# Reordering of weight-piece splitting on the Scalar and Vector engines within each expert step of the pipelined MoE

A Trainium2 kernel in raw Bass, reviewed for correctness before it was run.

## The reference

~~~python
import math
import jax, jax.numpy as jnp
from jax import lax
import numpy as np
D_MODEL = 1024
BATCH = 1
SEQ = 256
DEPTH = 2
DEC_BATCH = 8
DEC_SEQ = 8
PAST_LEN = 1024
PAGE_SIZE = 128
N_A_LAYERS = DEPTH // 2
N_B_LAYERS = DEPTH - N_A_LAYERS
POOL_WINDOWS = (2, 4, 8, 16)
N_POOL_GROUPS = len(POOL_WINDOWS)
POOL_GROUP_DIM = D_MODEL // N_POOL_GROUPS
POOL_STATE = max(POOL_WINDOWS) - 1
N_HEADS = 16
HEAD_DIM = D_MODEL // N_HEADS
N_KV_HEADS = 4
HEADS_PER_KV = N_HEADS // N_KV_HEADS
CMP_BLOCK = 32
CMP_STRIDE = 16
CMP_HIDDEN = 2 * HEAD_DIM
SEL_BLOCK = 64
N_SEL = 16
WINDOW = 512
Q_BLOCK = 128
SEL_Q_BLOCK = 64
N_PAGED_SLOTS = 4
ROPE_THETA = 10000.0
SCALE = HEAD_DIM ** -0.5
N_GROUPS = 4
EXPERTS_PER_GROUP = 4
N_EXPERTS = N_GROUPS * EXPERTS_PER_GROUP
D_EXPERT = 512
TOP_K_INNER = 2
EPS = 1e-6
NEG = -1e30
TINY = 1e-30
BIG = 1e4
kernel_name = 'yoco_pool_nsa_hmoe_step'
def rms_norm(x, g):
    xf = x.astype(jnp.float32)
    y = xf * lax.rsqrt(jnp.mean(xf * xf, axis=-1, keepdims=True) + EPS) * g.astype(jnp.float32)
    return y.astype(x.dtype)
def rope(x, pos):
    half = HEAD_DIM // 2
    inv = 1.0 / (ROPE_THETA ** (jnp.arange(half, dtype=jnp.float32) * (2.0 / HEAD_DIM)))
    ang = pos.astype(jnp.float32)[:, None] * inv[None, :]
    c = jnp.cos(ang)[None, :, None, :]
    s = jnp.sin(ang)[None, :, None, :]
    xf = x.astype(jnp.float32)
    x1, x2 = xf[..., :half], xf[..., half:]
    return jnp.concatenate([x1 * c - x2 * s, x2 * c + x1 * s], axis=-1).astype(x.dtype)
def masked_softmax(s, mask):
    s = jnp.where(mask, s.astype(jnp.float32), NEG)
    m = jnp.max(s, axis=-1, keepdims=True)
    p = jnp.where(mask, jnp.exp(s - m), 0.0)
    return p / jnp.maximum(jnp.sum(p, axis=-1, keepdims=True), TINY)
def pool_mix(ext, n_prev, w_pool, scale):
    T = ext.shape[1] - n_prev
    cs = jnp.pad(jnp.cumsum(ext.astype(jnp.float32), axis=1), ((0, 0), (1, 0), (0, 0)))
    end = jnp.arange(T) + (n_prev + 1)
    x_new = ext[:, n_prev:].astype(jnp.float32)
    outs = []
    for g, w in enumerate(POOL_WINDOWS):
        lo, hi = g * POOL_GROUP_DIM, (g + 1) * POOL_GROUP_DIM
        start = jnp.maximum(end - w, 0)
        cnt = (end - start).astype(jnp.float32)[None, :, None]
        mean = (cs[:, end, lo:hi] - cs[:, start, lo:hi]) / cnt
        outs.append(jnp.einsum('btc,cd->btd', (mean - x_new[..., lo:hi]).astype(ext.dtype), w_pool[g]))
    return (jnp.concatenate(outs, axis=-1) * scale).astype(ext.dtype)
def hmoe(xn, r_group, r_expert, w_gu, w_down):
    B, T, D = xn.shape
    x2 = xn.reshape(B * T, D)
    n = x2.shape[0]
    pg = jax.nn.softmax((x2 @ r_group).astype(jnp.float32), axis=-1)
    g_val, g_idx = lax.top_k(pg, 1)
    le = (x2 @ r_expert).astype(jnp.float32).reshape(n, N_GROUPS, EXPERTS_PER_GROUP)
    le_g = le[jnp.arange(n), g_idx[:, 0]]
    pe = jax.nn.softmax(le_g, axis=-1)
    e_val, e_idx = lax.top_k(pe, TOP_K_INNER)
    wts = g_val * (e_val / jnp.sum(e_val, axis=-1, keepdims=True))
    eid = g_idx * EXPERTS_PER_GROUP + e_idx
    comb = jnp.sum(jax.nn.one_hot(eid, N_EXPERTS, dtype=jnp.float32) * wts[..., None], axis=1)
    y = jnp.zeros((n, D), jnp.float32)
    for e in range(N_EXPERTS):
        gu = x2 @ w_gu[e]
        hdn = jax.nn.silu(gu[:, :D_EXPERT]) * gu[:, D_EXPERT:]
        y = y + comb[:, e:e + 1] * (hdn @ w_down[e]).astype(jnp.float32)
    return y.astype(xn.dtype).reshape(B, T, D)
def compress(raw, pe, w1, b1, w2):
    B, L = raw.shape[:2]
    n_chunk = L // CMP_STRIDE
    ratio = CMP_BLOCK // CMP_STRIDE
    nc = n_chunk - ratio + 1
    ch = raw[:, :n_chunk * CMP_STRIDE].reshape(B, n_chunk, CMP_STRIDE, N_KV_HEADS, HEAD_DIM)
    blocks = jnp.concatenate([ch[:, r:r + nc] for r in range(ratio)], axis=2)
    blocks = blocks + pe[None, None, :, None, :]
    flat = blocks.transpose(0, 1, 3, 2, 4).reshape(B, nc, N_KV_HEADS, CMP_BLOCK * HEAD_DIM)
    out = jax.nn.gelu(flat @ w1 + b1) @ w2
    return out.transpose(0, 2, 1, 3)
def sel_block_view(k_full):
    B, L = k_full.shape[:2]
    n_sb = -(-L // SEL_BLOCK)
    kp = jnp.pad(k_full, ((0, 0), (0, n_sb * SEL_BLOCK - L), (0, 0), (0, 0)))
    return kp.reshape(B, n_sb, SEL_BLOCK, N_KV_HEADS, HEAD_DIM).transpose(0, 3, 1, 2, 4).reshape(
        B, N_KV_HEADS, n_sb, SEL_BLOCK * HEAD_DIM)
def build_shared_kv(h, pos, kv_past, win_prev, kv_norm, w_kv, k_norm, cmp_pe, cmp_w1, cmp_b1, cmp_w2):
    B, T, _ = h.shape
    kv = (rms_norm(h, kv_norm) @ w_kv).reshape(B, T, 6, N_KV_HEADS, HEAD_DIM)
    k_sel = rope(rms_norm(kv[:, :, 2], k_norm[1]), pos)
    k_win = rope(rms_norm(kv[:, :, 4], k_norm[2]), pos)
    kv_new = jnp.stack([kv[:, :, 0], kv[:, :, 1], k_sel, kv[:, :, 3]], axis=2)
    win_rows = jnp.stack([k_win, kv[:, :, 5]], axis=2)
    if kv_past is None:
        kv_full = kv_new
    else:
        kv_full = jnp.concatenate([kv_past.astype(kv_new.dtype), kv_new], axis=1)
    ck = rms_norm(compress(kv_full[:, :, 0], cmp_pe[0], cmp_w1[0], cmp_b1[0], cmp_w2[0]), k_norm[0])
    cv = compress(kv_full[:, :, 1], cmp_pe[1], cmp_w1[1], cmp_b1[1], cmp_w2[1])
    cend = jnp.arange(ck.shape[2]) * CMP_STRIDE + (CMP_BLOCK - 1)
    ksb = sel_block_view(kv_full[:, :, 2])
    vsb = sel_block_view(kv_full[:, :, 3])
    if win_prev is None:
        win_new = win_rows[:, -min(WINDOW, T):]
        wk, wv, wpos = win_rows[:, :, 0], win_rows[:, :, 1], None
    else:
        nbuf = win_prev.shape[1]
        wfull = jnp.concatenate([win_prev.astype(win_rows.dtype), win_rows], axis=1)
        win_new = wfull[:, -nbuf:]
        wk, wv = wfull[:, :, 0], wfull[:, :, 1]
        wpos = jnp.concatenate([pos[0] - nbuf + jnp.arange(nbuf), pos])
    return {'ck': ck, 'cv': cv, 'cend': cend, 'ksb': ksb, 'vsb': vsb, 'wk': wk, 'wv': wv,
            'wpos': wpos, 'kv_new': kv_new, 'win_new': win_new}
def select_blocks(p_cmp, qpos, n_sb):
    pg = jnp.sum(p_cmp, axis=2)
    nc = pg.shape[-1]
    offs = jnp.arange(1 - CMP_BLOCK // CMP_STRIDE, SEL_BLOCK // CMP_STRIDE)
    ci = (SEL_BLOCK // CMP_STRIDE) * jnp.arange(n_sb)[:, None] + offs[None, :]
    ok = (ci >= 0) & (ci < nc)
    gathered = jnp.take(pg, jnp.clip(ci, 0, nc - 1), axis=-1)
    score = jnp.sum(jnp.where(ok, gathered, 0.0), axis=-1)
    j = jnp.arange(n_sb)[None, :]
    cur = (qpos // SEL_BLOCK)[:, None]
    selectable = j * SEL_BLOCK <= qpos[:, None]
    forced = (j == 0) | (j == cur) | (j == cur - 1)
    score = jnp.where(selectable, score + jnp.where(forced, BIG, 0.0), -BIG)
    _, idx = lax.top_k(score, min(N_SEL, n_sb))
    return idx
def sel_attend_chunk(q, idx, qpos, ksb, vsb):
    B, G, HP, Tq, _ = q.shape
    k = idx.shape[-1]
    flat = idx.reshape(B, G, Tq * k)
    bi = jnp.arange(B)[:, None, None]
    gi = jnp.arange(G)[None, :, None]
    kg = ksb[bi, gi, flat].reshape(B, G, Tq, k, SEL_BLOCK, HEAD_DIM)
    vg = vsb[bi, gi, flat].reshape(B, G, Tq, k, SEL_BLOCK, HEAD_DIM)
    s = jnp.einsum('bghtd,bgtksd->bghtks', q, kg).astype(jnp.float32) * SCALE
    kpos = idx[..., None] * SEL_BLOCK + jnp.arange(SEL_BLOCK)
    mask = (kpos <= qpos[:, None, None])[:, :, None]
    p = masked_softmax(s.reshape(B, G, HP, Tq, k * SEL_BLOCK), mask.reshape(B, G, 1, Tq, k * SEL_BLOCK))
    p = p.reshape(B, G, HP, Tq, k, SEL_BLOCK).astype(vg.dtype)
    return jnp.einsum('bghtks,bgtksd->bghtd', p, vg)
def sel_attend(q, idx, qpos, ksb, vsb):
    B, G, HP, T, DH = q.shape
    if T <= SEL_Q_BLOCK or T % SEL_Q_BLOCK:
        return sel_attend_chunk(q, idx, qpos, ksb, vsb)
    nq = T // SEL_Q_BLOCK
    qc = q.reshape(B, G, HP, nq, SEL_Q_BLOCK, DH).transpose(3, 0, 1, 2, 4, 5)
    ic = idx.reshape(B, G, nq, SEL_Q_BLOCK, idx.shape[-1]).transpose(2, 0, 1, 3, 4)
    pc = qpos.reshape(nq, SEL_Q_BLOCK)
    out = lax.map(lambda a: sel_attend_chunk(a[0], a[1], a[2], ksb, vsb), (qc, ic, pc))
    return out.transpose(1, 2, 3, 0, 4, 5).reshape(B, G, HP, T, DH)
def window_banded(q, k, v):
    B, G, HP, T, DH = q.shape
    nb = T // Q_BLOCK
    wb = WINDOW // Q_BLOCK
    def bands(x):
        xt = x.transpose(0, 2, 1, 3)
        xp = jnp.pad(xt, ((0, 0), (0, 0), (WINDOW, 0), (0, 0))).reshape(B, G, nb + wb, Q_BLOCK, DH)
        return jnp.concatenate([xp[:, :, w:w + nb] for w in range(wb + 1)], axis=3)
    kb, vb = bands(k), bands(v)
    qb = q.reshape(B, G, HP, nb, Q_BLOCK, DH)
    s = jnp.einsum('bghnqd,bgnkd->bghnqk', qb, kb).astype(jnp.float32) * SCALE
    qpos = jnp.arange(nb)[:, None] * Q_BLOCK + jnp.arange(Q_BLOCK)[None, :]
    kpos = jnp.arange(nb)[:, None] * Q_BLOCK - WINDOW + jnp.arange((wb + 1) * Q_BLOCK)[None, :]
    dq = qpos[:, :, None] - kpos[:, None, :]
    mask = (kpos[:, None, :] >= 0) & (dq >= 0) & (dq < WINDOW)
    p = masked_softmax(s, mask).astype(vb.dtype)
    return jnp.einsum('bghnqk,bgnkd->bghnqd', p, vb).reshape(B, G, HP, T, DH)
def window_buffer(q, qpos, k, v, kpos):
    s = jnp.einsum('bghtd,bkgd->bghtk', q, k).astype(jnp.float32) * SCALE
    dq = qpos[:, None] - kpos[None, :]
    p = masked_softmax(s, (dq >= 0) & (dq < WINDOW)).astype(v.dtype)
    return jnp.einsum('bghtk,bkgd->bghtd', p, v)
def to_groups(a):
    B, T = a.shape[:2]
    return a.reshape(B, T, N_KV_HEADS, HEADS_PER_KV, HEAD_DIM).transpose(0, 2, 3, 1, 4)
def from_groups(a):
    B, T = a.shape[0], a.shape[3]
    return a.transpose(0, 3, 1, 2, 4).reshape(B, T, N_HEADS, HEAD_DIM)
def nsa_mix(xn, qpos, ctx, w_qg, q_norm, w_o):
    B, T, _ = xn.shape
    qg = xn @ w_qg
    q = rms_norm(qg[..., :N_HEADS * HEAD_DIM].reshape(B, T, N_HEADS, HEAD_DIM), q_norm)
    gates = jax.nn.sigmoid(qg[..., N_HEADS * HEAD_DIM:].astype(jnp.float32)).reshape(B, T, 3, N_HEADS)
    qn_g = to_groups(q)
    qr_g = to_groups(rope(q, qpos))
    s = jnp.einsum('bghtd,bgnd->bghtn', qn_g, ctx['ck']).astype(jnp.float32) * SCALE
    p_cmp = masked_softmax(s, ctx['cend'][None, :] <= qpos[:, None])
    o_cmp = jnp.einsum('bghtn,bgnd->bghtd', p_cmp.astype(ctx['cv'].dtype), ctx['cv'])
    idx = select_blocks(p_cmp, qpos, ctx['ksb'].shape[2])
    o_sel = sel_attend(qr_g, idx, qpos, ctx['ksb'], ctx['vsb'])
    if ctx['wpos'] is None:
        o_win = window_banded(qr_g, ctx['wk'], ctx['wv'])
    else:
        o_win = window_buffer(qr_g, qpos, ctx['wk'], ctx['wv'], ctx['wpos'])
    o = (gates[:, :, 0, :, None] * from_groups(o_cmp).astype(jnp.float32)
         + gates[:, :, 1, :, None] * from_groups(o_sel).astype(jnp.float32)
         + gates[:, :, 2, :, None] * from_groups(o_win).astype(jnp.float32))
    return o.astype(xn.dtype).reshape(B, T, N_HEADS * HEAD_DIM) @ w_o
def trunk(x, pos, pool_prev, kv_past, win_prev, params):
    (norm_mix, norm_ffn, pool_w, pool_scale, kv_norm, w_kv, k_norm, cmp_pe, cmp_w1, cmp_b1, cmp_w2,
     w_qg, q_norm, w_o, router_group, router_expert, w_gate_up, w_down) = params
    h = x
    new_pool = []
    ctx = None
    for layer in range(DEPTH):
        if layer < N_A_LAYERS:
            xn = rms_norm(h, norm_mix[layer])
            if pool_prev is None:
                ext, n_prev = xn, 0
            else:
                ext, n_prev = jnp.concatenate([pool_prev[layer].astype(xn.dtype), xn], axis=1), POOL_STATE
            h = h + pool_mix(ext, n_prev, pool_w[layer], pool_scale[layer])
            new_pool.append(ext[:, -POOL_STATE:])
        else:
            if ctx is None:
                ctx = build_shared_kv(h, pos, kv_past, win_prev, kv_norm, w_kv, k_norm,
                                      cmp_pe, cmp_w1, cmp_b1, cmp_w2)
            bi = layer - N_A_LAYERS
            xn = rms_norm(h, norm_mix[layer])
            h = h + nsa_mix(xn, pos, ctx, w_qg[bi], q_norm[bi], w_o[bi])
        h = h + hmoe(rms_norm(h, norm_ffn[layer]), router_group[layer], router_expert[layer],
                     w_gate_up[layer], w_down[layer])
    return h, jnp.stack(new_pool), ctx['kv_new'], ctx['win_new']
def setup_inputs(seed: int = 0) -> dict:
    key = jax.random.key(seed)
    ks = jax.random.split(key, 24)
    f32 = jnp.float32
    def nrm(k, shape, scale):
        return jax.random.normal(k, shape, f32) * scale
    def gain(k, shape):
        return 1.0 + 0.02 * jax.random.normal(k, shape, f32)
    n_pages = PAST_LEN // PAGE_SIZE
    n_pool_pages = (DEC_BATCH * n_pages * 5) // 4
    page_table = jax.random.permutation(ks[4], n_pool_pages)[:DEC_BATCH * n_pages].reshape(
        DEC_BATCH, n_pages).astype(jnp.int32)
    qg_width = N_HEADS * HEAD_DIM + 3 * N_HEADS
    return {
        'x_prompt': nrm(ks[0], (BATCH, SEQ, D_MODEL), 1.0),
        'x_sample': nrm(ks[1], (DEC_BATCH, DEC_SEQ, D_MODEL), 1.0),
        'state_pool': nrm(ks[2], (N_A_LAYERS, DEC_BATCH, POOL_STATE, D_MODEL), 1.0),
        'cache_kv': nrm(ks[3], (n_pool_pages, PAGE_SIZE, N_PAGED_SLOTS, N_KV_HEADS, HEAD_DIM), 1.0),
        'page_table': page_table,
        'state_win': nrm(ks[5], (DEC_BATCH, min(WINDOW, PAST_LEN), 2, N_KV_HEADS, HEAD_DIM), 1.0),
        'norm_mix': gain(ks[6], (DEPTH, D_MODEL)),
        'norm_ffn': gain(ks[7], (DEPTH, D_MODEL)),
        'pool_w': nrm(ks[8], (N_A_LAYERS, N_POOL_GROUPS, POOL_GROUP_DIM, POOL_GROUP_DIM), POOL_GROUP_DIM ** -0.5),
        'pool_scale': gain(ks[9], (N_A_LAYERS, D_MODEL)),
        'kv_norm': gain(ks[10], (D_MODEL,)),
        'w_kv': nrm(ks[11], (D_MODEL, 6 * N_KV_HEADS * HEAD_DIM), D_MODEL ** -0.5),
        'k_norm': gain(ks[12], (3, HEAD_DIM)),
        'cmp_pe': nrm(ks[13], (2, CMP_BLOCK, HEAD_DIM), 0.1),
        'cmp_w1': nrm(ks[14], (2, CMP_BLOCK * HEAD_DIM, CMP_HIDDEN), (CMP_BLOCK * HEAD_DIM) ** -0.5),
        'cmp_b1': nrm(ks[15], (2, CMP_HIDDEN), 0.02),
        'cmp_w2': nrm(ks[16], (2, CMP_HIDDEN, HEAD_DIM), CMP_HIDDEN ** -0.5),
        'w_qg': nrm(ks[17], (N_B_LAYERS, D_MODEL, qg_width), D_MODEL ** -0.5),
        'q_norm': gain(ks[18], (N_B_LAYERS, HEAD_DIM)),
        'w_o': nrm(ks[19], (N_B_LAYERS, N_HEADS * HEAD_DIM, D_MODEL), (N_HEADS * HEAD_DIM) ** -0.5),
        'router_group': nrm(ks[20], (DEPTH, D_MODEL, N_GROUPS), D_MODEL ** -0.5),
        'router_expert': nrm(ks[21], (DEPTH, D_MODEL, N_EXPERTS), D_MODEL ** -0.5),
        'w_gate_up': nrm(ks[22], (DEPTH, N_EXPERTS, D_MODEL, 2 * D_EXPERT), D_MODEL ** -0.5),
        'w_down': nrm(ks[23], (DEPTH, N_EXPERTS, D_EXPERT, D_MODEL), D_EXPERT ** -0.5),
    }
def reference(x_prompt, x_sample, state_pool, cache_kv, page_table, state_win, norm_mix, norm_ffn,
              pool_w, pool_scale, kv_norm, w_kv, k_norm, cmp_pe, cmp_w1, cmp_b1, cmp_w2, w_qg, q_norm,
              w_o, router_group, router_expert, w_gate_up, w_down):
    params = (norm_mix, norm_ffn, pool_w, pool_scale, kv_norm, w_kv, k_norm, cmp_pe, cmp_w1, cmp_b1,
              cmp_w2, w_qg, q_norm, w_o, router_group, router_expert, w_gate_up, w_down)
    pos_p = jnp.arange(x_prompt.shape[1])
    y_prompt, new_pool_prompt, new_kv_prompt, new_win_prompt = trunk(
        x_prompt, pos_p, None, None, None, params)
    n_seq, n_pages = page_table.shape
    kv_past = cache_kv[page_table].reshape(n_seq, n_pages * PAGE_SIZE, N_PAGED_SLOTS, N_KV_HEADS, HEAD_DIM)
    pos_s = PAST_LEN + jnp.arange(x_sample.shape[1])
    y_sample, new_pool_sample, new_kv_sample, new_win_sample = trunk(
        x_sample, pos_s, state_pool, kv_past, state_win, params)
    return (y_prompt, y_sample, new_pool_prompt, new_pool_sample, new_kv_prompt, new_kv_sample,
            new_win_prompt, new_win_sample)
_drawn_inputs = setup_inputs
def setup_inputs(seed=0):
    import zlib
    import numpy as np
    out = dict(_drawn_inputs(seed))
    spreads = {}
    factors = {'kv_norm': 2.924, 'k_norm': 3.691, 'cmp_b1': 6.447, 'q_norm': 8.0}
    for name, (base, spread) in spreads.items():
        noise = np.random.default_rng([zlib.crc32(name.encode()), seed]).standard_normal(out[name].shape)
        drawn = base * np.exp(spread * noise) if base else spread * noise
        out[name] = __import__('jax').numpy.asarray(drawn.astype(out[name].dtype))
    for name, factor in factors.items():
        out[name] = (out[name] * factor).astype(out[name].dtype)
    return out
~~~

## The kernel before

This version passed the check below.

Parts that the change does not touch are left out, as marked.

~~~python
from contextlib import ExitStack, contextmanager
import concourse.bass as bass
from concourse import mybir
F32 = mybir.dt.float32
F32R = mybir.dt.float32r
I32 = mybir.dt.int32
ALU = mybir.AluOpType
ACT = mybir.ActivationFunctionType
AX = mybir.AxisListType
P = 128
D = 1024
KD = D // P
SEQ, NSEQ, STEPS = 256, 8, 8
NEWTOK = NSEQ * STEPS
TOK = SEQ + NEWTOK
TILE_ROWS = (P, P, NEWTOK)
NT = len(TILE_ROWS)
PAST, PAGE = 1024, 128
NPAGE = PAST // PAGE
WIN = 512
POOL_WINDOWS = (2, 4, 8, 16)
NPOOL = len(POOL_WINDOWS)
STATE = max(POOL_WINDOWS) - 1
GD = D // NPOOL
HD, NH, NKV = 64, 16, 4
HPG = NH // NKV
CHUNK = 16
HID = 2 * HD
NCP = SEQ // CHUNK - 1
NCS = PAST // CHUNK - 1
SELB = 64
NSB = PAST // SELB + 1
NE, NG, EPG, FE = 16, 4, 4, 512
CAP = 64
SCALE = HD ** -0.5
EPS = 1e-6
NEG = -1e30
CONST = {}
NCONST = {"C": 0, "CA": 0}
# ... lines 40 to 47 left out
NPM = SEQ * 2 + NEWTOK * 2
ARENA = 44288
class Map:
    WKV, WQG = 0, 12288
    HEADS = 20864
    KVROWS = HEADS + NT * 24 * HD
    WINROWS = KVROWS + NT * 4 * NKV * HD
    QROPE = 31248
    XT2 = 35344
    GAIN24 = XT2 + KD * TOK
    SQ = GAIN24 + 24 * HD
    ROT = SQ + 24 * HD
    QNT, QRT = 0, 2048
    QSN, QSR = 4096, 4608
    QB = 5120
    KTP = 8192
    KTN = KTP + 2 * 2 * SEQ
    VP = KTN + 2 * 2 * NEWTOK
    GS = VP + 2 * 2 * NKV * 3 * HD
    CKP = GS + 3 * NSEQ
    CVP = CKP + 2 * CHUNK
    W1 = 13600
    W2 = W1 + 2 * 2 * 8 * HID
    BIAS = W2 + 2 * 3 * HD
    PE = BIAS + 2 * HID
    ONES = PE + 32
    VNEW = 18700
    CVB = VNEW + NKV * HD
    SMALL = CVB + 2 * NKV * HD
    GATEL = SMALL + 256
    CV = HEADS
    PC = CV + NSEQ * NKV * HD
    BM = PC + NSEQ * HD
    RP = BM + NSEQ * 16
    CHUNKS = 33664
    PAGES = 33664
    HIDB = 30080
    CKB = HIDB + 4 * 256
    WINB = W1
    PT0, PT1 = 30080, 30080 + 14 * P
    PROW0, PROW1 = 5632, PAGES + 8192
    WO = 33664
    PTC = HEADS
    PTP = PTC + 16 * P
    PP = 30080
# ... lines 93 to 99 left out
def build(nc, I, O):
    with ExitStack() as ctx:
        def sb(name, shape, dtype=F32):
            return ctx.enter_context(nc.sbuf_tensor(name, shape, dtype))
        M = {}
# ... lines 105 to 112 left out
        M["ps"] = [ctx.enter_context(nc.psum_tensor(f"bank{i}", [P, 512], F32)) for i in range(8)]
        M["spill"] = nc.dram_tensor("ffn_input_T", [P, KD * TOK], F32, kind="Internal").ap()
# ... lines 115 to 119 left out
        with region(nc, M, "b", ARENA), nc.sbuf_tensor("attention_constants", [P, NCONST["CA"]], F32) as CA:
# ... lines 121 to 127 left out
def region(nc, M, tag, words):
    with nc.sbuf_tensor("modelT_" + tag, [P, KD, TOK], F32) as XT, \
            nc.sbuf_tensor("arena_" + tag, [P, words], F32) as A:
# ... lines 131 to 133 left out
def new_sem(nc, M, name):
    M["sems"].append(nc.alloc_semaphore(name))
# ... lines 136 to 168 left out
def pool_mixer(nc, I, O, M):
# ... lines 170 to 172 left out
    XN = A[:, 2 * D:5 * D].rearrange("p (i n) -> p i n", i=NT)
    SP = A[:, 5 * D:6 * D]
    PM = A[:, 6 * D:6 * D + NPOOL * NPM].rearrange("p (g n) -> p g n", g=NPOOL)
    at = 6 * D + NPOOL * NPM
    PW = A[:, at:at + NPOOL * 2 * GD].rearrange("p (g k n) -> p g k n", g=NPOOL, k=2)
# ... lines 178 to 181 left out
    S = STATE * NSEQ
# ... lines 183 to 260 left out
def norm_transpose(nc, I, M, tag, targets):
    H, ps, stat, gT = M["H"], M["ps"], M["stat"], M["gT"]
    Z = M["A"][:, 31248:31248 + NT * D].rearrange("p (i n) -> p i n", i=NT)
# ... lines 264 to 311 left out
def route(nc, I, M, R, layer):
# ... lines 313 to 318 left out
    WR = A[:, 4096:4096 + KD * 20].rearrange("p (k n) -> p k n", k=KD)
    L = take(NG + NE)
# ... lines 321 to 328 left out
    with ExitStack() as ctx:
# ... lines 330 to 363 left out
        def _(dve):
            st = Steps(dve, chain)
            V = nc.vector
# ... lines 367 to 436 left out
MAXOVER = min(NE, 2 * TOK // (CAP + 1))
NF = FE // P
PIECES = KD + NF
STAGES = 6
def ffn(nc, I, M, layer):
    with ExitStack() as ctx:
        def sb(name, shape, dtype=F32):
            return ctx.enter_context(nc.sbuf_tensor(f"ffn{layer}_{name}", shape, dtype))
        R = {
# ... lines 446 to 464 left out
def ffn_input(nc, I, M, R, layer, landed):
    H, XT, ps, stat, XP = M["H"], M["XT"], M["ps"], M["stat"], R["xp"]
    XN = M["A"][:, 0:NT * D].rearrange("p (i n) -> p i n", i=NT)
# ... lines 468 to 530 left out
def moe(nc, I, M, R, layer, landed):
    H, ps, XP, STG = M["H"], M["ps"], R["xp"], R["stage"]
    ident, slots = const(M, "ident"), const(M, "slots")
    real = lambda e: not isinstance(e, int) or 0 <= e < NE
    with ExitStack() as ctx:
        def sb(name, shape, dtype=F32):
            return ctx.enter_context(nc.sbuf_tensor(f"moe{layer}_{name}", shape, dtype))
        W = sb("weight_parts", [P, PIECES, 2, D], F32R)
        SG = sb("gather", [P, 2, NT, 4 * CAP], F32R)
        XE = sb("gathered_rows", [P, D])
        XS = sb("gatheredT", [P, KD, P], F32R)
        GE = sb("gate_up_rows", [P, D])
        GT = sb("gate_upT", [P, 2, NF * CAP])
        SIL, HR = sb("silu", [P, NF * CAP]), sb("hidden", [P, NF * CAP])
        HT = sb("hidden_parts", [P, NF, P], F32R)
        ST = sb("scatter", [P, 2, TOK], F32R)
        YP = sb("down_parts", [P, 2, 2, D], F32R)
        WS = sb("slot_weight", [P, 2])
# ... lines 549 to 557 left out
        NY = 2 * NT
# ... lines 559 to 563 left out
        def landings(e, p):
            if p < KD:
                more = 1 + p // STAGES
                if p % STAGES >= KD - STAGES and not (isinstance(e, int) and e == 0):
                    more -= 1
                return e * 32 + 16 * more
            return e * 32 + 16 * (2 if isinstance(e, int) and e == NE - 1 else 3)
        @block.sync
        def _(sp):
# ... lines 573 to 588 left out
            def down_pieces(e):
                for p in range(KD, PIECES):
                    sp.wait_ge(low, taken(e + 1, p - STAGES) if real(e + 1) else taken(e - 1, p))
                    load_piece(sp, I, R, layer, landed, e, p)
            def step(e, s):
                if real(e + 1):
                    gate_up_pieces(e + 1)
                down_pieces(e)
# ... lines 597 to 599 left out
        def _(pe):
# ... lines 601 to 610 left out
                                             XP[0:rows, part, i, half * 512:(half + 1) * 512],
                                             start=(part == 0 and i == 0), stop=(part == 1 and i == NT - 1))
                    last.then_inc(gathered, 1)
            def turn_gathered(e):
                for half in range(2):
                    pe.wait_ge(xe, e * 2 + half + 1)
                    reach(pe, xs, e * 2)
                    for k in range(4):
                        c = 4 * half + k
                        last = pe.transpose(ps[4 + half][:, k * P:(k + 1) * P], XE[:, c * P:(c + 1) * P], ident)
                    last.then_inc(xturned, 1)
            def gate_up(e, quarter):
                pe.wait_ge(xs, e * 2 + quarter + 1)
                if quarter == 0:
                    reach(pe, ge, e * 2)
                for k in range(4 * quarter, 4 * quarter + 4):
                    pe.wait_ge(low, taken(e, k))
                    for part in range(2):
                        for half in range(2):
                            last = pe.matmul(ps[half][:, :], XS[:, k, :], W[:, k, part, half * 512:(half + 1) * 512],
                                             start=(k == 0 and part == 0), stop=(k == KD - 1 and part == 1))
                    last.then_inc(used, 1)
            def scatter(e):
                turned = NE if isinstance(e, int) and e == NE else e + 1
                pe.wait_ge(yl, e * 2)
                for t, rows in enumerate(TILE_ROWS):
                    for half in range(2):
                        m = 2 * t + half
                        if m < 2:
                            pe.wait_ge((gate, up)[m], turned)
                        elif m < 4:
                            pe.wait_ge(xs, turned * 2)
                        else:
                            pe.wait_ge(added, e * NT + (m - 3 - NY))
                        for x in range(2):
                            for part in range(2):
                                last = pe.matmul(ps[2 + m % 4][0:rows, :], ST[:, x, t * P:t * P + rows],
                                                 YP[:, x, part, half * 512:(half + 1) * 512],
                                                 start=(x + part == 0), stop=(x + part == 2))
                        last.then_inc(scattered, 1)
            def turn_gate_up(e):
                for half in range(2):
                    pe.wait_ge(ge, e * 2 + half + 1)
                    if real(e + 1):
                        pe.wait_ge(xe, e * 2 + (half + 3))
                    else:
                        pe.wait_ge(added, (e - 1) * NT)
                    for f in range(NF):
                        last = pe.transpose(ps[2 + half][:, f * P:(f + 1) * P],
                                            GE[:, half * 512 + f * P:half * 512 + (f + 1) * P], ident)
                    last.then_inc(gturned, 1)
            def turn_scatter(e, s):
                reach(pe, yl, e * 2)
                for i, rows in enumerate(TILE_ROWS):
                    last = pe.transpose(ps[6][:, i * P:i * P + rows], SG[0:rows, s, i, CAP:3 * CAP].bitcast(F32),
                                        ident[0:rows, 0:rows])
                last.then_inc(sturned, 1)
                for i, rows in enumerate(TILE_ROWS):
                    rhs = R["combp"][0:rows, i, bass.ds(e, 1), :].rearrange("p a b -> p (a b)")
                    last = pe.matmul(ps[7][:, 0:2], SG[0:rows, s, i, CAP:3 * CAP], rhs, start=(i == 0), stop=(i == NT - 1))
                last.then_inc(wsum, 1)
            def down(e):
                pe.wait_ge(hh, e + 1)
                pe.wait_ge(hl, e + 1)
                pe.wait_ge(st_ready, e + 1)
                pe.wait_ge(ws, e + 1)
                for f in range(NF):
                    pe.wait_ge(low, taken(e, KD + f))
                    for part in range(2):
                        for half in range(2):
                            last = pe.matmul(ps[6 + half][:, :], HT[:, f, :],
                                             W[:, KD + f, part, half * 512:(half + 1) * 512],
                                             start=(f == 0 and part == 0), stop=(f == NF - 1 and part == 1))
                    last.then_inc(used, 1)
            def step(e, s):
                if real(e):
                    gate_up(e, 0)
                if s == 1 and not (isinstance(e, int) and e == 1):
                    scatter(e - 1)
                if real(e - 1):
                    turn_scatter(e - 1, 1 - s)
                if real(e):
                    gate_up(e, 1)
                if real(e) and real(e + 1):
                    gather(e + 1, 1 - s)
                if real(e - 1):
                    down(e - 1)
                if real(e) and real(e + 1):
                    turn_gathered(e + 1)
                if real(e):
                    turn_gate_up(e)
            gather(0, 0)
            turn_gathered(0)
            over_experts(pe, step)
            step(NE, 0)
            scatter(NE)
        @block.scalar
        def _(act):
            A = nc.scalar
            def high_part(e, p):
                act.wait_ge(landed[p % STAGES], landings(e, p))
                if real(e - 1):
                    act.wait_ge(used, taken(e - 1, p))
                A.copy(W[:, p, 0, :], STG[:, p % STAGES, :]).then_inc(high, 1)
            def copy_gathered(e):
                for half in range(2):
                    act.wait_ge(gathered, e * 2 + half + 1)
                    reach(act, xturned, e * 2)
                    A.copy(XE[:, half * 512:(half + 1) * 512], ps[2 + half][:, :]).then_inc(xe, 1)
            def copy_turned(e):
                for half in range(2):
                    act.wait_ge(xturned, e * 2 + half + 1)
                    if half == 0 and real(e - 1):
                        act.wait_ge(used, taken(e - 1, KD - 1))
                    A.copy(XS[:, 4 * half:4 * half + 4, :].rearrange("p k t -> p (k t)"), ps[4 + half][:, :])\
                        .then_inc(xs, 1)
            def down_high(e, s):
                for half in range(2):
                    act.wait_ge(used, taken(e, PIECES - 1))
                    if s == 0:
                        reach(act, scattered, e * NT)
                    A.activation(YP[:, s, 0, half * 512:(half + 1) * 512], ps[6 + half][:, :], ACT.Copy,
                                 scale=WS[:, s:s + 1]).then_inc(yh, 1)
            def silu_of(e):
                act.wait_ge(gate, e + 1)
                reach(act, hidden, e)
                act.activation(SIL[:, :], GT[:, 0, :], ACT.Silu).then_inc(silu, 1)
            def hidden_high(e):
                act.wait_ge(hidden, e + 1)
                if real(e - 1):
                    act.wait_ge(used, taken(e - 1, PIECES - 1))
                A.copy(HT[:, :, 0:CAP], HR[:, :].rearrange("p (f t) -> p f t", f=NF)).then_inc(hh, 1)
            def copy_scatter(e, s):
                act.wait_ge(sturned, e + 1)
                reach(act, scattered, (e - s) * NT)
                A.copy(ST[:, s, :], ps[6][:, 0:TOK]).then_inc(st_ready, 1)
            def copy_gate_up(e):
                for half in range(2):
                    act.wait_ge(used, taken(e, KD - 1))
                    reach(act, gturned, e * 2)
                    A.copy(GE[:, half * 512:(half + 1) * 512], ps[half][:, :]).then_inc(ge, 1)
            def step(e, s):
                more = real(e) and real(e + 1)
                if real(e - 1):
                    high_part(e - 1, KD)
                    silu_of(e - 1)
                    high_part(e - 1, KD + 1)
                    hidden_high(e - 1)
                    high_part(e - 1, KD + 2)
                    high_part(e - 1, KD + 3)
                    copy_scatter(e - 1, 1 - s)
                if more:
                    for p in range(4):
                        high_part(e + 1, p)
                if real(e):
                    copy_gate_up(e)
                if more:
                    copy_gathered(e + 1)
                    high_part(e + 1, 4)
                    high_part(e + 1, 5)
                if real(e - 1):
                    down_high(e - 1, 1 - s)
                if more:
                    copy_turned(e + 1)
                    high_part(e + 1, 6)
                    high_part(e + 1, 7)
            copy_gathered(0)
            copy_turned(0)
            for p in range(KD):
                high_part(0, p)
            over_experts(act, step)
            step(NE, 0)
        @block.vector
        def _(dve):
            V = nc.vector
            def low_part(e, p):
                dve.wait_ge(high, taken(e, p))
                V.tensor_tensor(W[:, p, 1, :], STG[:, p % STAGES, :], W[:, p, 0, :].bitcast(F32), ALU.subtract)\
                    .then_inc(low, 1)
            def build_gather(e, s):
                reach(dve, sturned, e - 1)
                reach(dve, wsum, e - 1)
                V.tensor_tensor(SG[:, s, :, CAP:3 * CAP].rearrange("p i (r k) -> p i r k", r=2),
                                slots.unsqueeze(1).unsqueeze(1).broadcast_to([P, NT, 2, CAP]),
                                R["rank"][:, :, bass.ds(e, 1)].unsqueeze(2).broadcast_to([P, NT, 2, CAP]),
                                ALU.is_equal).then_inc(sg, 1)
            def sum_turned(e):
                for half in range(2):
                    dve.wait_ge(gturned, e * 2 + half + 1)
                    if half == 0:
                        reach(dve, hidden, e)
                    V.tensor_reduce(GT[:, half, :].rearrange("p (f t) -> p f t", f=NF),
                                    ps[2 + half][:, :].rearrange("p (f a t) -> p f t a", f=NF, a=2), AX.X, ALU.add)\
                        .then_inc((gate, up)[half], 1)
            def hidden_of(e):
                dve.wait_ge(silu, e + 1)
                dve.wait_ge(up, e + 1)
                reach(dve, hl, e)
                reach(dve, hh, e)
                V.tensor_tensor(HR[:, :], SIL[:, :], GT[:, 1, :], ALU.mult).then_inc(hidden, 1)
            def hidden_low(e):
                dve.wait_ge(hh, e + 1)
                V.tensor_tensor(HT[:, :, CAP:2 * CAP], HR[:, :].rearrange("p (f t) -> p f t", f=NF),
                                HT[:, :, 0:CAP].bitcast(F32), ALU.subtract).then_inc(hl, 1)
            def slot_weights(e, s):
                dve.wait_ge(wsum, e + 1)
                if real(e - 2):
                    dve.wait_ge(yl, e * 2 - 2)
                V.tensor_reduce(WS[:, s:s + 1], ps[7][:, 0:2], AX.X, ALU.add).then_inc(ws, 1)
            def down_low(e, s):
                for half in range(2):
                    dve.wait_ge(yh, e * 2 + half + 1)
                    cols = slice(half * 512, (half + 1) * 512)
                    V.scalar_tensor_tensor(YP[:, s, 1, cols], ps[6 + half][:, :], WS[:, s:s + 1],
                                           YP[:, s, 0, cols].bitcast(F32), ALU.mult, ALU.subtract).then_inc(yl, 1)
            def add_sums(e):
                for t, rows in enumerate(TILE_ROWS):
                    for half in range(2):
                        m = 2 * t + half
                        dve.wait_ge(scattered, e * NT + (m + 1 - NY))
                        hv = H[0:rows, t, half * 512:(half + 1) * 512]
                        V.tensor_tensor(hv, ps[2 + m % 4][0:rows, :], hv, ALU.add).then_inc(added, 1)
            def step(e, s):
                more = real(e) and real(e + 1)
                if real(e - 1):
                    sum_turned(e - 1)
                    low_part(e - 1, KD)
                    hidden_of(e - 1)
                    low_part(e - 1, KD + 1)
                    hidden_low(e - 1)
                    low_part(e - 1, KD + 2)
                    low_part(e - 1, KD + 3)
                if s == 1 and not (isinstance(e, int) and e == 1):
                    add_sums(e - 1)
                if real(e - 1):
                    slot_weights(e - 1, 1 - s)
                    if more:
                        build_gather(e + 1, 1 - s)
                if more:
                    for p in range(6):
                        low_part(e + 1, p)
                if real(e - 1):
                    down_low(e - 1, 1 - s)
                if more:
                    low_part(e + 1, 6)
                    low_part(e + 1, 7)
            zeroed = new_sem(nc, M, f"moe{layer}_zeroed")
            V.memset(SG[:, :, :, 0:CAP].bitcast(F32), 0.0).then_inc(zeroed, 1)
            V.memset(SG[:, :, :, 3 * CAP:].bitcast(F32), 0.0).then_inc(zeroed, 1)
            dve.wait_ge(zeroed, 2)
            build_gather(0, 0)
            build_gather(1, 1)
            for p in range(KD):
                low_part(0, p)
            over_experts(dve, step)
            step(NE, 0)
            add_sums(NE)
            dve.wait_ge(added, NE // 2 * NY)
def moe_over(nc, I, M, R, layer):
    H, ps, comb = M["H"], M["ps"], R["comb_over"]
    with ExitStack() as ctx:
        def sb(name, shape, dtype=F32):
            return ctx.enter_context(nc.sbuf_tensor(f"over{layer}_{name}", shape, dtype))
        XT, GU, DN = sb("xT", [P, KD, TOK]), sb("gate_up", [P, KD, 2 * FE]), sb("down", [P, NF, D])
        SIL, HDN = sb("silu", [P, NF, TOK]), sb("hidden", [P, NF, TOK])
        sem = lambda n: new_sem(nc, M, f"over{layer}_{n}")
        x_in, w_in, turn = sem("x_landed"), sem("weights_landed"), sem("expert_turn")
        pair, silu, hid, y_ready, y_added = (sem("gate_up_ready"), sem("silu_ready"), sem("hidden_ready"),
                                             sem("y_ready"), sem("y_added"))
        block = ctx.enter_context(nc.Block())
        def over_list(eng, body, before=None):
            n = eng.value_load(R["over"][0:1, MAXOVER:MAXOVER + 1], min_val=0, max_val=MAXOVER)
            with eng.If(n > 0):
                if before:
                    before()
                with eng.Fori(0, MAXOVER) as k:
                    with eng.If(n > k):
                        e = eng.value_load(R["over"][0:1, bass.ds(k, 1)], min_val=0, max_val=NE - 1)
                        body(k, e)
        @block.sync
        def _(sp):
            def load_x():
                sp.dma_start(XT[:, :, :].rearrange("p k t -> p (k t)"), M["spill"]).then_inc(x_in, 16)
            def load(k, e):
                sp.wait_ge(turn, k + 1)
                sp.dma_start(GU[:, :, :], I["w_gate_up"][layer][bass.ds(e, 1)].rearrange("a (k p) n -> p (a k) n", p=P))\
                    .then_inc(w_in, 16)
                sp.dma_start(DN[:, :, :], I["w_down"][layer][bass.ds(e, 1)].rearrange("a (k p) n -> p (a k) n", p=P))\
                    .then_inc(w_in, 16)
            over_list(sp, load, load_x)
        @block.tensor
        def _(pe):
            def expert(k, e):
                pe.wait_ge(turn, k + 1)
                pe.wait_ge(x_in, 16)
                pe.wait_ge(w_in, k * 32 + 32)
                for f in range(NF):
                    for u in range(2):
                        for c in range(KD):
                            last = pe.matmul(ps[2 * f + u][:, 0:TOK], GU[:, c, u * FE + f * P:u * FE + (f + 1) * P],
                                             XT[:, c, :], start=(c == 0), stop=(c == KD - 1))
                    last.then_inc(pair, 1)
                pe.wait_ge(hid, k * NF + NF)
                for t, rows in enumerate(TILE_ROWS):
                    for half in range(2):
                        for f in range(NF):
                            last = pe.matmul(ps[2 * t + half][0:rows, :], HDN[:, f, t * P:t * P + rows],
                                             DN[:, f, half * 512:(half + 1) * 512], start=(f == 0), stop=(f == NF - 1))
                        last.then_inc(y_ready, 1)
            over_list(pe, expert)
        @block.scalar
        def _(act):
            def expert(k, e):
                for f in range(NF):
                    act.wait_ge(pair, k * NF + (f + 1))
                    act.activation(SIL[:, f, :], ps[2 * f][:, 0:TOK], ACT.Silu).then_inc(silu, 1)
            over_list(act, expert)
        @block.vector
        def _(dve):
            def expert(k, e):
                for f in range(NF):
                    dve.wait_ge(silu, k * NF + (f + 1))
                    nc.vector.tensor_tensor(HDN[:, f, :], ps[2 * f + 1][:, 0:TOK], SIL[:, f, :], ALU.mult).then_inc(hid, 1)
                for t, rows in enumerate(TILE_ROWS):
                    for half in range(2):
                        dve.wait_ge(y_ready, k * (2 * NT) + (2 * t + half + 1))
                        hv = H[0:rows, t, half * 512:(half + 1) * 512]
                        c = comb[0:rows, t, bass.ds(e, 1)]
                        nc.vector.scalar_tensor_tensor(hv, ps[2 * t + half][0:rows, :], c, hv, ALU.mult, ALU.add)\
                            .then_inc(y_added, 1)
                dve.wait_ge(y_added, k * (2 * NT) + 2 * NT)
                nc.vector.memset(SIL[0:1, 0, 0:1], 0.0).then_inc(turn, 1)
            def first_turn():
                nc.vector.memset(SIL[0:1, 0, 0:1], 0.0).then_inc(turn, 1)
            over_list(dve, expert, first_turn)
def store_result(nc, O, M):
    with ExitStack() as ctx:
        stored = new_sem(nc, M, "y_stored")
        block = ctx.enter_context(nc.Block())
        @block.sync
        def _(sp):
            for i, rows in enumerate(TILE_ROWS):
                dst = O["y_prompt"][0, i * P:(i + 1) * P, :] if i < 2 else O["y_sample"].rearrange("b t d -> (b t) d")
                sp.dma_start(dst, M["H"][0:rows, i, :]).then_inc(stored, 16)
            sp.wait_ge(stored, 16 * NT)
def view(M, at, *dims):
    n = 1
    for d in dims:
        n *= d
    names = "abcd"[:len(dims)]
    v = M["A"][:, at:at + n]
    if len(dims) == 1:
        return v
    return v.rearrange(f"p ({' '.join(names)}) -> p {' '.join(names)}", **dict(zip(names, dims)))
def stage_attention(nc, I, O, M):
    norm_transpose(nc, I, M, "mix1", [(2, M["XT"]), (3, view(M, Map.XT2, KD, TOK))])
    project(nc, I, O, M)
    turn_heads(nc, I, M)
    compress_prompt(nc, I, O, M)
    compress_samples(nc, I, M)
    attend_samples(nc, I, M)
    attend_prompt(nc, I, M)
    output_projection(nc, M)
def project(nc, I, O, M):
    XT, XT2, ps, stat = M["XT"], view(M, Map.XT2, KD, TOK), M["ps"], M["stat"]
    WKV, WQG = view(M, Map.WKV, KD, 6 * NKV * HD), view(M, Map.WQG, KD, NH * HD + 3 * NH)
    HEADS = view(M, Map.HEADS, NT, 24, HD)
    KV, WN = view(M, Map.KVROWS, NT, 4 * NKV * HD), view(M, Map.WINROWS, NT, 2 * NKV * HD)
    QR = view(M, Map.QROPE, NT, NH, HD)
    GAIN, SQ = view(M, Map.GAIN24, 24, HD), view(M, Map.SQ, 24, HD)
    t1, t2 = view(M, Map.ROT, 24, HD // 2), view(M, Map.ROT + 24 * HD // 2, 24, HD // 2)
    gates = M["gates"]
    cos = const(M, "cos").rearrange("p (i d) -> p i d", i=NT)
    sin = const(M, "sin").rearrange("p (i d) -> p i d", i=NT)
    KW = NKV * HD
    chunks = [(XT2, WKV, 0, 512), (XT2, WKV, 512, 512), (XT2, WKV, 1024, 512),
              (XT, WQG, 0, 512), (XT, WQG, 512, 512), (XT, WQG, 1024, 3 * NH)]
    NC = len(chunks)
    with ExitStack() as ctx:
        sem = lambda n: new_sem(nc, M, "proj_" + n)
        kv_in, q_in, gains_in = sem("kv_weights_landed"), sem("q_weights_landed"), sem("gains_landed")
        product, copied, parts = sem("product_ready"), sem("product_copied"), sem("part_copied")
        squared, scaled, rooted = sem("squares_ready"), sem("mean_ready"), sem("root_ready")
        chain, roped, stored = sem("chain"), sem("rows_roped"), sem("rows_stored")
        block = ctx.enter_context(nc.Block())
        @block.sync
        def _(sp):
            for h in range(2):
                ks = slice(4 * h, 4 * h + 4)
                sp.dma_start(WKV[:, ks, :], I["w_kv"].rearrange("(k p) n -> p k n", p=P)[:, ks, :]).then_inc(kv_in, 16)
            sp.dma_start(WQG, I["w_qg"][0].rearrange("(k p) n -> p k n", p=P)).then_inc(q_in, 16)
            for lo, hi, src in ((0, 4, I["k_norm"][1:2, :]), (4, 8, I["k_norm"][2:3, :]), (8, 24, I["q_norm"][0:1, :])):
                sp.dma_start(GAIN[:, lo:hi, :], src.unsqueeze(1).broadcast_to([1, hi - lo, HD])
                             .broadcast_to([P, hi - lo, HD])).then_inc(gains_in, 16)
            sp.dma_start(O["new_win_sample"][:, 0:WIN - STEPS], I["state_win"][:, STEPS:WIN]).then_inc(stored, 16)
            for i in range(NT):
# ... lines 1007 to 1064 left out
        def _(dve):
            V = nc.vector
# ... lines 1067 to 1093 left out
def turn_heads(nc, I, M):
    ps, gates = M["ps"], M["gates"]
    HEADS, QR = view(M, Map.HEADS, NT, 24, HD), view(M, Map.QROPE, NT, NH, HD)
    KV, WN = view(M, Map.KVROWS, NT, 4, NKV * HD), view(M, Map.WINROWS, NT, 2, NKV * HD)
    QT = [view(M, Map.QNT, 2, HPG, SEQ), view(M, Map.QRT, 2, HPG, SEQ)]
    QS = [view(M, Map.QSN, 2, HPG, NEWTOK), view(M, Map.QSR, 2, HPG, NEWTOK)]
    KTP, KTN = view(M, Map.KTP, 4, SEQ), view(M, Map.KTN, 4, NEWTOK)
    VP, VNEW = view(M, Map.VP, 2, 2, NKV, 3 * HD), view(M, Map.VNEW, NKV * HD)
    GS, GL = view(M, Map.GS, 3, NSEQ), view(M, Map.GATEL, 3, NH, STEPS)
# ... lines 1103 to 1123 left out
    NB = len(batches)
# ... lines 1125 to 1176 left out
def compress_prompt(nc, I, O, M):
    ps, stat = M["ps"], M["stat"]
    W1, W2 = view(M, Map.W1, 2, 2, 8, HID), view(M, Map.W2, 2, 3 * HD)
    PEC, BIAS, ONES = view(M, Map.PE, 2, 2, 8), view(M, Map.BIAS, 2, HID), view(M, Map.ONES, 260)
    CR = view(M, Map.CHUNKS, 2, 8 * NKV, 2, HD)
    RP = view(M, Map.RP, 2, 8, NKV, CHUNK)
    HIDP = view(M, Map.HIDB, 2, NKV, NCP)
    CKP, CVP = view(M, Map.CKP, 2, CHUNK), view(M, Map.CVP, NKV, 3 * HD)
    SQ, RS = view(M, Map.CKB, 2, NCP), view(M, Map.CKB + 64, 2, NCP)
    B1 = view(M, Map.CKB + 128, 2, HID)
    KG = M["kgain"]
    ident, blockones = const(M, "ident"), const(M, "blockones")
    NCH = NCP + 1
    with ExitStack() as ctx:
# ... lines 1191 to 1260 left out
        def _(dve):
            V = nc.vector
# ... lines 1263 to 1286 left out
def compress_samples(nc, I, M):
    ps, stat = M["ps"], M["stat"]
    W1, W2 = view(M, Map.W1, 2, 2, 8, HID), view(M, Map.W2, 2, 3 * HD)
    BIAS, ONES, KG = view(M, Map.BIAS, 2, HID), view(M, Map.ONES, 260), M["kgain"]
    RAW = view(M, Map.PAGES, 2, NPAGE, 2, 256)
    HIDB = view(M, Map.HIDB, 2, 2, 256)
    NB = NCS + 1
    SQ = view(M, Map.CKB, 2, NB)
    RS = view(M, Map.CKB + 128, 2, NB)
    CKT = view(M, Map.CKB + 256, 2, NB)
    PR = view(M, Map.CKB + 384, NB)
    SCORE, KEY = view(M, Map.CKB + 448, NSB - 3), view(M, Map.CKB + 464, NSB - 3)
    CV, PC, BM = view(M, Map.CV, NSEQ, NKV * HD), view(M, Map.PC, NSEQ, NB), view(M, Map.BM, NSEQ, 16)
    GS = view(M, Map.GS, 3, NSEQ)
    QS, QB = view(M, Map.QSN, 2, HPG, NEWTOK), view(M, Map.QB, 2, 2, P)
    sm = view(M, Map.SMALL, 16)
    blockones, headsum, iota = const(M, "blockones"), const(M, "headsum"), const(M, "iota")
    NBLK = NPAGE * (PAGE // CHUNK) * NKV
    with ExitStack() as ctx:
# ... lines 1306 to 1313 left out
        DCH = 11
# ... lines 1315 to 1419 left out
        def _(dve):
            V = nc.vector
# ... lines 1422 to 1456 left out
            DCHN = [0]
# ... lines 1458 to 1465 left out
def attend_samples(nc, I, M):
    ps, OT = M["ps"], M["XT"]
    SEL = view(M, Map.PAGES, 2, NPAGE, 512)
    WB = view(M, Map.WINB, 2, 2048)
    QS, QB = view(M, Map.QSR, 2, HPG, NEWTOK), view(M, Map.QB, 2, 2, P)
    KTN = view(M, Map.KTN, 2, 2, NEWTOK)
    VNEW, CVB = view(M, Map.VNEW, NKV * HD), view(M, Map.CVB, 2, NKV * HD)
    CV, PC, BM = view(M, Map.CV, NSEQ, NKV * HD), view(M, Map.PC, NSEQ, NCS + 1), view(M, Map.BM, NSEQ, 16)
    GS = view(M, Map.GS, 3, NSEQ)
    NEW = PAST
    WCOL = PAST + 2 * NEWTOK
    CCOL = WCOL + WIN
    NCOL = CCOL + NCS + 1
    NTILE = 14
    PR = [view(M, Map.PROW0, NCOL), view(M, Map.PROW1, NCOL)]
    PT = [view(M, Map.PT0, NTILE, P), view(M, Map.PT1, NTILE, P)]
# ... lines 1482 to 1485 left out
    with ExitStack() as ctx:
# ... lines 1487 to 1494 left out
        DCH = 10
# ... lines 1496 to 1630 left out
        def _(dve):
            V = nc.vector
# ... lines 1633 to 1678 left out
def attend_prompt(nc, I, M):
    ps, OT, gates = M["ps"], M["XT"], M["gates"]
    QN, QR = view(M, Map.QNT, 2, HPG, SEQ), view(M, Map.QRT, 2, HPG, SEQ)
    KT, CKP = view(M, Map.KTP, 2, 2, SEQ), view(M, Map.CKP, 2, CHUNK)
    VP, CVP = view(M, Map.VP, 2, 2, NKV, 3 * HD), view(M, Map.CVP, NKV, 3 * HD)
    PTC = view(M, Map.PTC, NH, P)
    PTP = view(M, Map.PTP, 2, 4, P)
    PP = view(M, Map.PP, 3, 2, SEQ)
    PCM = view(M, Map.PP + 6 * SEQ, NH, CHUNK)
# ... lines 1688 to 1693 left out
    WO = view(M, Map.WO, KD, D)
    units = [(t, hd) for t in range(2) for hd in range(NH)]
    NU = len(units)
# ... lines 1697 to 1702 left out
    with ExitStack() as ctx:
# ... lines 1704 to 1714 left out
        def _(pe):
            def scores(n):
# ... lines 1717 to 1720 left out
                K = P * (t + 1)
# ... lines 1722 to 1787 left out
        def _(act):
            def unit(n):
                t, hd = units[n]
                K = P * (t + 1)
# ... lines 1792 to 1822 left out
        def _(dve):
            V = nc.vector
# ... lines 1825 to 1843 left out
            def before(n):
                t, hd = units[n]
                K = P * (t + 1)
# ... lines 1847 to 1855 left out
            def after(n):
                t, hd = units[n]
                K = P * (t + 1)
# ... lines 1859 to 1902 left out
def constant_tables():
# ... lines 1904 to 1925 left out
    put("iota", np.tile(np.arange(1, NSB - 2), (P, 1)))
# ... lines 1927 to 1929 left out
    put("first", np.tile(np.arange(NG, 0, -1), (P, 1)))
    put("before", p[:, None] < p[None])
    put("ones", np.ones((P, P)))
    put("slots", np.tile(np.arange(CAP), (P, 1)))
    put("experts", np.tile(np.arange(NE), (P, 1)))
# ... lines 1935 to 1961 left out
_PLAIN = ["x_prompt", "x_sample", "state_pool", "state_win", "norm_mix", "norm_ffn", "pool_w", "pool_scale", "w_kv", "cmp_w1",
          "cmp_b1", "cmp_w2", "w_qg", "w_o", "router_group", "router_expert", "w_gate_up", "w_down", "k_norm", "q_norm"]
_OUTS = [("y_prompt", (1, SEQ, D)), ("y_sample", (NSEQ, STEPS, D)), ("new_pool_prompt", (1, 1, STATE, D)),
# ... lines 1965 to 1967 left out
def kernel(**inputs):
# ... lines 1969 to 1990 left out
    for name, a in arrays.items():
        a = np.ascontiguousarray(a)
        feed[f"in_{name}"] = a
        I[name] = nc.dram_tensor(f"in_{name}", a.shape, mybir.dt.from_np(a.dtype), kind="ExternalInput").ap()
    for name, shape in _OUTS:
        O[name] = nc.dram_tensor(f"out_{name}", shape, F32, kind="ExternalOutput").ap()
# ... lines 1997 to 2000 left out
~~~

## The change

The expert loop splits every fp32 weight piece into a high part on the Scalar engine and a low part on the Vector engine, and interleaves this with copies out of PSUM. The change moves the splits of the next expert's gate/up pieces earlier in the step: the Vector engine does pieces 0 to 2 around `add_sums`, and the Scalar engine does pieces 4 to 7 before `down_high` and `copy_turned`. Stage buffers are thereby freed sooner, so weight DMAs start earlier and the engines wait less. The set of instructions, the semaphores and the waits inside each helper stay as they were.

~~~diff
--- before.py
+++ after.py
@@ -757,24 +757,26 @@
                     high_part(e - 1, KD + 1)
                     hidden_high(e - 1)
                     high_part(e - 1, KD + 2)
                     high_part(e - 1, KD + 3)
-                    copy_scatter(e - 1, 1 - s)
                 if more:
                     for p in range(4):
                         high_part(e + 1, p)
+                if real(e - 1):
+                    copy_scatter(e - 1, 1 - s)
+                if more:
+                    high_part(e + 1, 4)
                 if real(e):
                     copy_gate_up(e)
                 if more:
+                    high_part(e + 1, 5)
                     copy_gathered(e + 1)
-                    high_part(e + 1, 4)
-                    high_part(e + 1, 5)
+                    high_part(e + 1, 6)
+                    high_part(e + 1, 7)
                 if real(e - 1):
                     down_high(e - 1, 1 - s)
                 if more:
                     copy_turned(e + 1)
-                    high_part(e + 1, 6)
-                    high_part(e + 1, 7)
             copy_gathered(0)
             copy_turned(0)
             for p in range(KD):
                 high_part(0, p)
@@ -839,22 +841,24 @@
                     low_part(e - 1, KD + 1)
                     hidden_low(e - 1)
                     low_part(e - 1, KD + 2)
                     low_part(e - 1, KD + 3)
+                if more:
+                    low_part(e + 1, 0)
+                    low_part(e + 1, 1)
                 if s == 1 and not (isinstance(e, int) and e == 1):
                     add_sums(e - 1)
+                if more:
+                    low_part(e + 1, 2)
                 if real(e - 1):
                     slot_weights(e - 1, 1 - s)
                     if more:
                         build_gather(e + 1, 1 - s)
                 if more:
-                    for p in range(6):
+                    for p in range(3, KD):
                         low_part(e + 1, p)
                 if real(e - 1):
                     down_low(e - 1, 1 - s)
-                if more:
-                    low_part(e + 1, 6)
-                    low_part(e + 1, 7)
             zeroed = new_sem(nc, M, f"moe{layer}_zeroed")
             V.memset(SG[:, :, :, 0:CAP].bitcast(F32), 0.0).then_inc(zeroed, 1)
             V.memset(SG[:, :, :, 3 * CAP:].bitcast(F32), 0.0).then_inc(zeroed, 1)
             dve.wait_ge(zeroed, 2)
~~~

## The check

The check is the build for the chip, then a run in the instruction-level simulator with its race detector on. The run must end, and the outputs must be finite and agree with the reference within bounds. The ways it can end:

A. it passes
B. a data race: two accesses to the same memory (SBUF, PSUM or DRAM) that nothing orders, a PSUM bank conflict among them
C. a semaphore race: a wait that different increments can meet, or an increment or clear that is not ordered with a wait and can change what the wait sees
D. deadlock or hang: instructions wait on each other for ever, whether the build finds the cycle, the simulator stops, or the run times out
E. NaN or inf turns up in an output or on the way
F. wrong values: finite, but they differ from the reference by more than the check allows
G. a read of memory that was never written or still holds another tile's data, or an access out of bounds
H. the build refuses the kernel: no space, an operand or instruction that the hardware rules do not allow, or a check of the builder such as low-precision accumulation
I. the chip stops the program with an error

## The review, before the run

The change only permutes helper calls inside `step` on ACT and DVE. Two things can break: a count that assumes an order, and a cycle across engines.

**Counts.** `high`, `low` and `used` share `taken(e, p)`, whose body is not shown. They need the sequence (e+1, 0..7) after (e-1, 8..11).
- ACT still issues (e-1, 8..11), then (e+1, 0..3), 4, 5, 6, 7.
- DVE issues (e-1, 8..11), then 0, 1, 2 and `range(3, KD)`.
- No piece is lost, repeated or swapped, so every `taken` and `landings` value keeps its meaning.
- Stage 2 lands (0,2)=16, (1,2)=32, (0,8)=48, (2,2)=64, which matches `landings`.

**Deadlock, step e.**
- DVE now does `low_part(e + 1, 0)` and `low_part(e + 1, 1)` before `add_sums(e - 1)`. PE's `scatter(e - 1)` waits on `added` for m=4 and 5, so DVE must not wait on PE work behind that scatter.
- Those low parts need `high_part(e + 1, 0..1)`, which needs `used >= taken(e, 0..1)`. That comes from `gate_up(e, 0)`, before the scatter on PE. Their stages need low of (e,6) and (e,7), done in the previous step. No cycle.
- `low_part(e + 1, 2)` needs `high_part(e + 1, 2)`, hence `used` of (e,2), also before the scatter. Stage 2 was freed by low of (e-1,8), at the top of this DVE step.
- `copy_scatter(e - 1)` now follows high 0..3. These need only `gate_up(e, 0)` and stages freed by low (e,6..7) and (e-1,8..9). PE's `down(e - 1)` waits for `st_ready`, later in its order.
- `high_part(e + 1, 4)` needs `gate_up(e, 1)`. PE reaches it once `add_sums` has freed the scatter's banks; ACT owes PE nothing in between.
- `high_part(e + 1, 6)` and 7, now before `down_high`, need SP to reload stages 0 and 1 after low (e+1,0) and (e+1,1). DVE does those early, without needing `down_high`.
- `copy_gathered(e + 1)` needs `gather`, hence `build_gather`. On DVE that needs `sturned` and `wsum` from `turn_scatter(e - 1)`, and only low 0..2 in front of it.
- `low_part(e + 1, 3..7)` before `down_low` needs high 3..7, all before `down_high`. No loop back to DVE.

**Edges.**
- Step 0 has no expert e-1: low 1,0..7 and high 1,0..7 run without scatter work.
- Step 15 has `more` false: `copy_scatter(14)`, `copy_gate_up(15)` and `down_high(14)` run in the old order.
- `step(NE, 0)` is also unchanged.

**Buffers and banks.**
- W: high waits `used`, low waits `high`, PE waits `low`. Safe.
- STG: SP reloads after `low`, which implies ACT's read is done. Safe.
- Bank 6: `copy_scatter` reads after `sturned`; `down` overwrites after `st_ready`. The later copy costs only time.
- Bank 7 and WS: guarded by `wsum`, `ws` and the `yl` wait.
- Banks 2 to 5: `build_gather` still follows `sum_turned` and `add_sums` on DVE, so any reliance of `gather` on `sg` holds. `turn_gathered` follows through `xe`.
- ST and YP: `copy_scatter` keeps its `scattered` wait and still precedes `down_high`.
- XS: `copy_turned` keeps its wait on `used >= taken(e, KD-1)`.
- GE, GT, HT, SIL, XE: neither waits nor relative order changed.

**Numerics.** Same operations on the same operands, and the accumulation order into H is unchanged. No new shapes, dtypes or uninitialised reads.

**Least trust.** The low parts placed before `add_sums` in odd steps, because PE blocks inside `scatter` on DVE's progress. It closes since high 0..2 depend only on `gate_up(e, 0)`. The hidden bodies of `taken`, `gather` and `gate_up_pieces` leave a small residue.

Chances: A 92%, B 3%, C 1%, D 3%, E 0%, F 1%, G 0%, H 0%, I 0%.
Forecast: A.

## The result

The version failed with a data race.

~~~text
PsumBankConflict: PSUM bank conflict (core 0): PE WRITE(bank5) and the earlier Activation READ(bank5) both use PSUM bank 5, partitions 0-31, and nothing orders them: the earlier instruction is Activation instruction #96 and engine PE is only synchronized with Activation instructions through #95. Two engines may not access one 2048-byte PSUM bank within the same 32-partition quadrant at the same time, reads included and whether or not their bytes overlap (here partitions 0-127 on Activation and 0-127 on PE): the bank is one single-ported RAM per partition and the hardware does not arbitrate. On trn2 the NEFF runs to completion and NRT reports TRAINIUM_NC_ERROR_TYPE_PSUM_COLLISION (NRT_EXEC_COMPLETED_WITH_ERR, code 1004), a colliding read can return corrupted data and a colliding Activation or DVE write is mostly dropped; measured for every pairing of a PE write, an Activation read or write and a DVE read or write in one block, clean across quadrants and across banks. Order the two with a semaphore wait, or put them on different banks. (neuron-cc's scheduler fences such pairs, in a pass concourse does not run; Tile serializes the accesses to each PSUM bank.)
Prior Instruction I-1987 : ACT TensorCopy wait:S[moe0_rows_turned]>=R[Activation_tmp_1960] out=[dt.float32r@moe0_gatheredT_set+512:[[1024, 128], [1, 512]]] in=[dt.float32@bank5_set:[[512, 128], [1, 512]]]  update:S[moe0_gatheredT_ready]++1
Current Instruction I-1282 :  PE Matmult wait:S[moe0_gatheredT_ready]>=R[PE_tmp_1201] out=[dt.float32@bank5_set:[[512, 128], [1, 512]]] in=[dt.float32r@moe0_down_parts_set+512:[[4096, 128], [1, 512]], dt.float32r@moe0_scatter_set+128:[[640, 128], [1, 128]]] start_tensor_calc=True stop_tensor_calc=False tile_size=(128, 128) tile_position=(0, 0) 
~~~

## The repair

A later version passed the same check. Against the failing version:

~~~diff
--- before.py
+++ after.py
@@ -633,19 +633,19 @@
             def scatter(e):
                 turned = NE if isinstance(e, int) and e == NE else e + 1
                 pe.wait_ge(yl, e * 2)
                 for t, rows in enumerate(TILE_ROWS):
                     for half in range(2):
                         m = 2 * t + half
                         if m < 2:
                             pe.wait_ge((gate, up)[m], turned)
                         elif m < 4:
-                            pe.wait_ge(xs, turned * 2)
+                            pe.wait_ge(xs, 2 * NE if isinstance(e, int) and e == NE else e * 2 + 4)
                         else:
                             pe.wait_ge(added, e * NT + (m - 3 - NY))
                         for x in range(2):
                             for part in range(2):
                                 last = pe.matmul(ps[2 + m % 4][0:rows, :], ST[:, x, t * P:t * P + rows],
                                                  YP[:, x, part, half * 512:(half + 1) * 512],
                                                  start=(x + part == 0), stop=(x + part == 2))
                         last.then_inc(scattered, 1)
             def turn_gate_up(e):
~~~

## Why

The conflict is between `copy_turned` on ACT and `scatter` on PE, over bank 5.

**The two instructions.** The prior one reads bank 5 and writes `gatheredT` at +512. That is half 1 of `copy_turned`, `XS[:, 4 * half:4 * half + 4, :]`, from `ps[4 + half]`. The current one reads the down parts at +512 (half 1) and the scatter matrix at +128 (t = 1). So m = 3, and `ps[2 + m % 4]` is bank 5. It is the first of that group's four matmuls.

**The wait in front of it.** Step e, with s = 1, calls `scatter(e - 1)`. There `turned` equals the step's e, so m = 2 and m = 3 wait for `xs` to reach 2e. `copy_turned` adds two per expert, so 2e covers experts 0 to e-1 only. Expert e's copies raise `xs` to 2e+1 (bank 4) and 2e+2 (bank 5).

In step 3, for example, `scatter(2)` waits for 6, and the bank 5 copy of expert 3 makes it 8. PE has already passed `gate_up(e, 0)`, which waits for 2e+1, so the scatter's `xs` wait adds nothing. PE knows of half 0 and not of half 1. This fits "only synchronized with Activation instructions through #95" with the reader at #96.

**Why the earlier version passed.** Another path supplied the order:
- ACT ended step e-1 with `copy_turned(e)`, then high 6 and high 7 of expert e.
- DVE's low 6 and low 7 of expert e waited on those.
- In step e, DVE's `sum_turned(e - 1)` came after them and incremented `gate` and `up`.
- At m = 0 and m = 1 the scatter waits for `gate` and `up` to reach `turned`.

So reaching m = 3 implied that both halves of `copy_turned(e)` were done.

**What the change removed.** It moved `high_part(e + 1, 6)` and `high_part(e + 1, 7)` in front of `down_high` and `copy_turned`. DVE can now finish low 0 to 7 of expert e without `copy_turned(e)`. The other link, `yl` through `down_low(e - 2)`, rests on `down_high(e - 2)`, which also precedes the copy. No path is left.

**The repair.** It keeps the new order and replaces `turned * 2` by `e * 2 + 4`. With the argument e-1 this is 2e+2, both halves of expert e's copy, so the read of bank 5 is ordered directly. That cures the race.

It adds no cycle: `gate_up(e, 1)`, the next `xs` consumer on PE, needs the same 2e+2, and `copy_turned(e)` depends only on PE work before this scatter. The last call, `scatter(NE)`, keeps 2·NE. For argument 14 the value is 32, which experts 0 to 15 supply.

**Unrelated lines.** The move of `copy_scatter`, the places of high 4 and 5, and the DVE reordering do not matter here. Moving high 6 and 7 back behind `copy_turned` should also restore the old path (not run).

**Not settled.** The message does not say whether the two accesses overlapped in simulated time or were only unordered.

## On a chip

The missing order is real. The PSUM skill page says that a TensorE write against a ScalarE read in one bank and quadrant raises `PSUM_COLLISION`, ends with status 1004 and mostly gives the reader wrong data. Whether the two would meet in time is not shown: by the code, PE runs the rest of `gate_up(e, 0)` and the scatter groups for banks 2 to 4 first, so a late ACT copy would be needed.

## The review in hindsight

The review opened with "Two things can break: a count that assumes an order, and a cycle across engines." It left out a third: an order that existed only because one engine's later instruction stood behind an earlier one. A reordering can break exactly that.

Its bank entry, "Banks 2 to 5: `build_gather` still follows `sum_turned` and `add_sums` on DVE", looked at DVE and at `xe`. It never paired the scatter's write of banks 4 and 5 with `copy_turned`'s read of them. For XS it checked only that `copy_turned` "keeps its wait on `used >= taken(e, KD-1)`", a condition for starting the copy and not the one for reusing its source bank.

The printed line `pe.wait_ge(xs, turned * 2)` would have shown it. Putting step 3 in gives 6, while `copy_turned(3)` runs to 8. The next question is what else orders half 1, and the answer was high 6 and 7 standing behind `copy_turned`, the very lines the diff moves.

The deadlock tracing held up: the repaired version keeps the same order of calls and passes.

## What to carry to other kernels

When a change only moves calls on one engine, every semaphore count can stay right while an order is lost. For each moved call, list what stood before it that no longer does, and find every reader that relied on its increment as proof of that earlier work. For each PSUM bank, put a real trip number into the wait that guards reuse and check that it covers the last read, not the one an expert earlier. A wait that an earlier wait on the same engine already satisfies guards nothing.
